# A change to a kernel

A Trainium2 kernel in raw Bass. Each change is traced through the code before it is run; then its result is given, and at the end why.

## The inputs

From the reference program:

~~~python
D_MODEL = 1024
BATCH = 1
SEQ = 512
DEPTH = 2
DEC_BATCH = 8
DEC_SEQ = 8
PAST_LEN = 4096
PAGE_SIZE = 128
N_MIXERS = 2
N_LAYERS_A = (DEPTH + 1) // 2
N_LAYERS_B = DEPTH // 2
PLE_DIM = 256
CONV_W = 4
D_RNN = 1536
N_BLOCKS_A = 6
BLOCK_A = D_RNN // N_BLOCKS_A
LRU_C = 8.0
INNER_M = 2 * D_MODEL
N_HEADS_M = 4
HEAD_DIM_M = INNER_M // N_HEADS_M
QKV_BLOCK = 4
N_QKV_BLOCKS = INNER_M // QKV_BLOCK
CHUNK_M = 64
D_FF = ((8 * D_MODEL + 3 * 256 - 1) // (3 * 256)) * 256
EPS = 1e-6
kernel_name = "hybrid_rglru_mlstm_decoder_step"
~~~

The reference program's inputs, by name, type and shape:

~~~text
x_prompt: float32 [1, 512, 1024]
x_sample: float32 [8, 8, 1024]
state_rglru_conv: float32 [1, 8, 3, 1536]
state_rglru_h: float32 [1, 8, 1536]
state_mlstm_conv: float32 [1, 8, 3, 2048]
state_mlstm_C: float32 [1, 8, 4, 512, 512]
state_mlstm_n: float32 [1, 8, 4, 512]
state_mlstm_m: float32 [1, 8, 4]
p_prompt: float32 [2, 1, 512, 256]
p_sample: float32 [2, 8, 8, 256]
norm_mix: float32 [2, 1024]
norm_ffn: float32 [2, 1024]
norm_final: float32 [1024]
rg_w_in: float32 [1, 1024, 3072]
rg_conv_w: float32 [1, 4, 1536]
rg_conv_b: float32 [1, 1536]
rg_w_r: float32 [1, 6, 256, 256]
rg_b_r: float32 [1, 1536]
rg_w_i: float32 [1, 6, 256, 256]
rg_b_i: float32 [1, 1536]
rg_lambda: float32 [1, 1536]
rg_w_out: float32 [1, 1536, 1024]
ml_w_in: float32 [1, 1024, 4096]
ml_conv_w: float32 [1, 4, 2048]
ml_conv_b: float32 [1, 2048]
ml_w_q: float32 [1, 512, 4, 4]
ml_w_k: float32 [1, 512, 4, 4]
ml_w_v: float32 [1, 512, 4, 4]
ml_w_gates: float32 [1, 6144, 8]
ml_b_gates: float32 [1, 8]
ml_norm: float32 [1, 2048]
ml_w_out: float32 [1, 2048, 1024]
ffn_w_up: float32 [2, 1024, 5632]
ffn_w_down: float32 [2, 2816, 1024]
ple_w_proj: float32 [2, 256, 1024]
ple_w_gate: float32 [2, 1024, 1024]
ple_b_gate: float32 [2, 1024]
~~~

## The kernel

This version passes the check below. Parts that the changes do not touch are left out, as marked.

~~~python
import itertools
from contextlib import ExitStack, contextmanager
import concourse.bass as bass
from concourse import mybir
F32 = mybir.dt.float32
F32R = mybir.dt.float32r
ALU = mybir.AluOpType
ACT = mybir.ActivationFunctionType
ds = bass.ds
P = 128
D_MODEL, SEQ, DEC_B, DEC_S = 1024, 512, 8, 8
N_STOK = DEC_B * DEC_S
GROUP_T = N_STOK // 2
T = SEQ + N_STOK
# ... lines 15 to 18 left out
HEADS, HD = 4, 512
CX, CR, CI, CF = D_MODEL // P, D_RNN // P, INNER // P, D_FF // P
GROUPS = [(0, 8), (8, 8), (16, 6)]
EPS = 1e-6
# ... lines 23 to 30 left out
RING = 4
FIRST = 1
# ... lines 33 to 39 stand in the diff
STATE_JOBS = 4
X_PAIRS_DONE = 6 * CX // 2
# ... lines 42 to 56 left out
def head_order(h):
    tail = [("u2", UNIT_BANKS), ("ds", (1,)), ("pv2", (2,)), ("pv3", (3,)), ("n0", (0,)), ("u3", UNIT_BANKS), ("den", (2,)),
            ("u4", UNIT_BANKS), ("cp0", (3,)), ("hp", (2,)), ("u5", UNIT_BANKS), ("cp1", (1,)), ("u6", UNIT_BANKS), ("cp2", (2,)),
# ... lines 60 to 67 stand in the diff
    return [("qt", UNIT_BANKS), ("qs", (0,)), ("ks", (1,)), ("v0", (2,)), ("v1", (3,)), ("kt", UNIT_BANKS), ("vs", (0, 1)), ("v2", (2,)),
            ("hn", (3,)), ("st", (4, 5)), ("v3", (2,)), ("v4", (3,)), ("sc0", (1,)), ("u0", UNIT_BANKS), ("sc13", (2,)), ("sc2s", (3,)),
            ("u1", UNIT_BANKS), ("r0", (1,)), ("r1", (2,)), ("r2", (3,)), ("r3", (1,)), ("pv0", (2,)), ("pv1", (3,))] + tail
PIECES = [(h - 1 if name == "hn" else h, name, banks) for h in range(HEADS) for name, banks in head_order(h)] + [(HEADS - 1, "hn", (4,))]
BANKS = {(h, name): banks for h, name, banks in PIECES}
DONE = {(h, name): i + 1 for i, (h, name, _) in enumerate(PIECES)}
DIAG_USED = [max(DONE[h, name] for name in ("v4", "qt", "qs", "kt", "ks", "vs")) for h in range(HEADS)]
def at(h, name):
    return BANKS[h, name][0]
FREED = {(h, name, b): sum(b in banks for _, _, banks in PIECES[:i + 1])
# ... lines 78 to 80 left out
class Tally:
    looped = None
    def __init__(self, step=1):
        self.step, self.at, self.k, self.j, self.per = step, 0, 0, None, 0
    def adv(self, n=1):
        if self.j is None:
            assert Tally.looped is None, "a tally that the loop doesn't know"
            self.at += n
        else:
            self.k += n
        return self.now()
    def now(self):
        if self.j is None or not self.per:
            return (self.at + self.k) * self.step
        return self.j * (self.per * self.step) + (self.at + self.k) * self.step
# ... lines 96 to 108 left out
def hybrid_trunk(nc, I, O):
    ctx = ExitStack()
    with ctx:
        def sb_in(stack, name, shape, dt=F32):
            return stack.enter_context(nc.sbuf_tensor(name, shape, dt))
# ... lines 114 to 116 left out
        def sem(name, credit=0):
            s = ctx.enter_context(nc.semaphore(name))
            credits[id(s)] = credit
            return s
# ... lines 121 to 129 left out
        SQUARE_SUM = sb("SQUARE_SUM", [P, 2, T])
        SQUARES = sb("SQUARES", [P, 2, T])
# ... lines 132 to 136 left out
        EPS_COL = sb("EPS_COL", [P, 1])
# ... lines 138 to 157 left out
        def above(stack, name, kb):
# ... lines 159 to 167 stand in the diff
            above(pr, "weightsr", 24 + 36 + 36 + 36)
# ... lines 169 to 188 left out
        with ExitStack() as p0:
# ... lines 190 to 197 left out
            TANH_T = sb_in(p0, "TANH_T", [P, 2, T])
# ... lines 199 to 217 left out
        with ExitStack() as p2:
# ... lines 219 to 228 left out
            K_T = sb_in(p2, "K_T", [P, 4, T])
            Q_T = sb_in(p2, "Q_T", [P, 4, T])
# ... lines 231 to 240 left out
            EXP_ROW = sb_in(p2, "EXP_ROW", [HEADS, T])
# ... lines 242 to 249 left out
        EXP_NEG_M, DEN, SCALE_F = SQUARE_SUM[:, 0, :], SQUARE_SUM[:, 1, :], SQUARES[:, 1, :]
# ... lines 251 to 255 left out
        ROWS_KEPT = nc.dram_tensor("rows_kept", [HEADS, 2 * T + N_STOK], F32).ap()
        def old_w(h):
            return rows_of[h % 2][:, 2, :]
        ps = ctx.enter_context(nc.psum_tensor("ps", [P, 8, 512], F32))
# ... lines 260 to 270 left out
        act_step, dve_step, pool_step = sem("act_step"), sem("dve_step"), sem("pool_step")
# ... lines 272 to 293 left out
        piece_done = sem("piece_done")
        bank_freed = [sem(f"bank{i}_freed") for i in range(8)]
        wbd_ready, sel_ready, v_stack_in, k_stack_in = sem("wbd_ready"), sem("sel_ready"), sem("v_stack_in"), sem("k_stack_in")
# ... lines 297 to 302 stand in the diff
        c_loaded = [sem(f"c_loaded{i}") for i in range(CSLOTS)]
        c_stored = [sem(f"c_stored{i}", 16 * FIRST) for i in range(CSLOTS)]
        sd_ready, h_done = sem("sd_ready"), sem("h_done")
# ... lines 306 to 314 left out
        RB = RSTD[:, :].rearrange("p (h n) -> p h n", h=2).unsqueeze(1).broadcast_to([P, 2, 2, HALF_T])
# ... lines 316 to 324 left out
        def _(sp):
# ... lines 326 to 329 left out
            def slab(src):
# ... lines 331 to 334 left out
                sp.dma_start(W_RAW[:, s], src).then_inc(raw_loaded[s], 16)
# ... lines 336 to 339 left out
            def rg_slab(src, own, dve_own):
# ... lines 341 to 346 left out
                sp.dma_start(W_RAW[:, s], src).then_inc(raw_loaded[s], 16)
# ... lines 348 to 378 left out
            def ffn(layer):
                up, down = I["ffn_w_up"][layer], I["ffn_w_down"][layer]
                for g0, gn in GROUPS:
# ... lines 382 to 385 left out
                    ks = gn // 2
# ... lines 387 to 426 left out
            def store_c(n):
# ... lines 428 to 430 left out
                for bank in (4 + 2 * half, 5 + 2 * half):
                    sp.wait_ge(bank_freed[bank], FREED[h, f"u{u}", bank])
                sp.dma_start(O["ml_C_s"][0, b:b + 2, h, kc * P:kc * P + P, :].rearrange("b p v -> p b v"),
                             C_HALVES[:, slot]).then_inc(c_stored[slot], 16)
            def store_cp(h, half):
                for kc in (2 * half, 2 * half + 1):
                    bank = BANKS[h, f"cp{kc}"][0]
                    sp.wait_ge(bank_freed[bank], FREED[h, f"cp{kc}", bank])
                sp.dma_start(O["ml_C_p"][0, 0, h, 256 * half:256 * half + 256, :].rearrange("(k p) v -> p k v", p=P),
                             C_PROMPT[:, 2 * half:2 * half + 2, :]).then_inc(cp_stored[half], 16)
            def spread_rows(h):
                for name in ("den", "ds"):
                    bank = at(h - 1, name)
                    sp.wait_ge(bank_freed[bank], FREED[h - 1, name, bank])
                sp.wait_ge(piece_done, DONE[h - 1, "ds"])
                sp.dma_start(PROBS[:, 0:SEQ], ROWS_KEPT[h:h + 1, 0:SEQ].broadcast_to([P, SEQ])).then_inc(rows_spread, 16)
                sp.dma_start(EXP_NEG_M[:, 0:SEQ], ROWS_KEPT[h:h + 1, T:T + SEQ].broadcast_to([P, SEQ])).then_inc(rows_spread, 16)
                for k, c0 in enumerate((SEQ, T + SEQ, 2 * T)):
                    sp.dma_start(rows_of[h % 2][:, k, :], ROWS_KEPT[h:h + 1, c0:c0 + N_STOK].broadcast_to([P, N_STOK])).then_inc(rows_spread, 16)
            sp.wait_ge(slab_used, lo_t.now() + DVE_SLABS + 2 * RING)
# ... lines 451 to 453 left out
            sp.dma_start(ROWS_KEPT[:, 0:T], MAX_ROW[:, :]).then_inc(rows_stored, 16)
# ... lines 455 to 460 stand in the diff
                    if n == HALVES - 2:
                        for slot in RAW_SLOTS:
# ... lines 463 to 509 left out
        def _(pool):
            slabs, step, conv_t, sq_t, misc = Tally(), Tally(), Tally(), Tally(), Tally()
# ... lines 512 to 514 left out
            def split_lo():
# ... lines 516 to 521 left out
                pool.tensor_tensor(W_LO[:, s], W_RAW[:, s], W_HI[:, s].bitcast(F32), ALU.subtract).then_inc(lo_ready, 1)
            def clear_acc():
                pool.memset(SQUARE_SUM[:, :, :], 0.0).then_inc(acc_clear, 1)
            def add_sq():
                pool.wait_ge(sq_ready, sq_t.adv())
                pool.tensor_tensor(SQUARE_SUM[:, :, :], SQUARE_SUM[:, :, :], SQUARES[:, :, :], ALU.add).then_inc(acc_ready, 1)
# ... lines 528 to 530 left out
            pool.wait_ge(pool_step, step.adv())
# ... lines 532 to 540 left out
            pool.memset(EPS_COL[:, :], EPS).then_inc(const_ready, 1)
            pool.wait_ge(const_ready, 1)
            def keep(t, pattern, base, mult):
                pool.affine_select(out=t, in_=t, compare_op=ALU.is_ge, fill=0.0, base=base, pattern=pattern,
                                   channel_multiplier=mult).then_inc(pool_step, 1)
                pool.wait_ge(pool_step, step.adv())
# ... lines 547 to 558 left out
            def rg_pads(c0):
                pool.tensor_copy(
                    XB_PAD[:, :, XB0:XB0 + DEC_B * SEG].rearrange("p m (b t) -> p m b t", b=DEC_B)[:, :, :, 0:TAIL],
                    RG_STATE_IN[:, ds(c0, 2), 0:24].rearrange("p m (b t) -> p m b t", b=DEC_B)).then_inc(pads_ready, 1)
# ... lines 563 to 611 left out
            def ffn(gh=G_HI, gl=G_LO):
                for g, (g0, gn) in enumerate(GROUPS):
# ... lines 614 to 618 left out
                    ks = gn // 2
# ... lines 620 to 642 left out
            def link(ins):
                ins.then_inc(pool_step, 1)
                pool.wait_ge(pool_step, step.adv())
# ... lines 646 to 704 left out
            def v_stack(h):
                for g in range(2):
                    t0 = SEQ + g * GROUP_T
# ... lines 708 to 712 left out
            def key_tokens(h):
                bank = at(h, "ks")
                pool.wait_ge(bank_freed[bank], FREED[h, "ks", bank])
                for g in range(2):
                    t0 = SEQ + g * GROUP_T
# ... lines 718 to 764 left out
        def _(act):
            slabs, step, sq_t, misc, jobs = Tally(), Tally(), Tally(), Tally(), Tally()
# ... lines 767 to 770 left out
            def link(ins):
                ins.then_inc(act_step, 1)
                act.wait_ge(act_step, step.adv())
# ... lines 774 to 786 left out
            def prep(c0, gain, hi, norm=True):
                act.wait_ge(x_ready, xr.adv())
                stand_alone(act)
                for m in range(2):
                    if gain is None:
                        ins = act.activation(hi[:, ds(c0 + m, 1), :], X[:, ds(c0 + m, 1), :], ACT.Copy)
                    else:
                        ins = act.activation(hi[:, ds(c0 + m, 1), :], X[:, ds(c0 + m, 1), :], ACT.Copy,
                                             scale=VECS1[:, ds(gain + c0 + m, 1)])
# ... lines 796 to 802 left out
            def std(s):
                uses[s].adv()
                act.wait_ge(misc_done, misc.adv() + FIRST)
                act.activation(RSTD[:, :].rearrange("p (h n) -> p h n", h=2), ps[:, 4 * s:4 * s + 2, 0:HALF_T], ACT.Sqrt,
                               bias=EPS_COL[:, :], scale=1.0 / D_MODEL).then_inc(psum_freed[s], 1)
# ... lines 808 to 940 left out
            def ffn(last_out, gh):
                for g, (g0, gn) in enumerate(GROUPS):
                    with loop(act, gn // 2, {**split_per(8), jobs: 8, uses[0]: 1, uses[1]: 1, blk: 1}) as j:
# ... lines 944 to 955 left out
                        act.activation(gh[:, ds(2 * j, 2), :], GATED[:, :, :], ACT.Copy).then_inc(y_hi, 1)
                    ks = gn // 2
# ... lines 958 to 968 left out
            def ple(layer, P_HI, P_PROJ, gain, dst, acc0):
                act.wait_ge(misc_done, misc.adv() + FIRST)
                act.activation(P_HI[:, :, 0:SEQ], ps[:, 0:4:2, 0:SEQ], ACT.Copy)
                act.activation(P_HI[:, :, SEQ:T], ps[:, 1:4:2, 0:N_STOK], ACT.Copy).then_inc(pt_hi, 1)
                uses[0].adv()
                for m in range(4):
# ... lines 975 to 978 left out
                    act.activation(pair4(P_PROJ[:, 2 * m:2 * m + 2, :]), psum4(s), ACT.Copy).then_inc(psum_freed[s], 1)
                act.wait_ge(acc_clear, acc0)
                def body(j):
                    for m in range(2):
# ... lines 983 to 988 left out
                        act.wait_ge(x_ready, xr.now())
# ... lines 990 to 994 left out
                        if dst is None:
                            act.wait_ge(x_ready, xr.adv())
                            act.wait_ge(acc_ready, sq_t.adv() - 1)
                            act.activation(SQUARES[:, :, :], X[:, ds(4 * j + 2 * m, 2), :], ACT.Square).then_inc(sq_ready, 1)
# ... lines 999 to 1010 left out
            def ml_pads(n):
                if n:
                    act.wait_ge(conv_done, RG_N + n + FIRST)
                act.activation(XM_PAD[:, :, XB0:XB0 + DEC_B * SEG].rearrange("p m (b t) -> p m b t", b=DEC_B)[:, :, :, 0:TAIL],
                               ML_CONV_IN[:, 2 * n:2 * n + 2, :].rearrange("p m (b t) -> p m b t", b=DEC_B), ACT.Copy).then_inc(pads_ready, 1)
            def value(h, i):
                n, bank = TOKEN_TILES[i][1], at(h, f"v{i}")
                act.wait_ge(piece_done, DONE[h, f"v{i}"])
                act.activation(V_ROWS[0:n, i, :], ps[0:n, bank, :], ACT.Copy).then_inc(bank_freed[bank], 1)
            ml_pads(0)
            for n in range(8):
# ... lines 1022 to 1030 left out
                act.activation(ms, samples[:, :, :, TAIL:SEG], ACT.Copy).then_inc(xm_copied, 1)
                act.activation(ML_CONV_OUT[:, 2 * n:2 * n + 2, 0:24].rearrange("p m (b t) -> p m b t", b=DEC_B), samples[:, :, :, DEC_S:SEG], ACT.Copy)
                act.activation(ML_CONV_OUT[:, 2 * n:2 * n + 2, 24:27], XM_PAD[:, :, XB0 - TAIL:XB0], ACT.Copy).then_inc(tails_out, 1)
# ... lines 1034 to 1043 left out
            def query(h, c):
                bank = BANKS[h, "qt"][c]
                act.wait_ge(piece_done, DONE[h, "qt"])
                act.activation(Q_T[:, c, 0:SEQ], ps[:, bank, :], ACT.Copy).then_inc(bank_freed[bank], 1)
            def sample_columns(h, name, t):
                bank = at(h, name)
                act.wait_ge(piece_done, DONE[h, name])
                act.activation(t[:, :, SEQ:T], ps[:, bank, 0:4 * N_STOK].rearrange("p (c t) -> p c t", c=4), ACT.Copy)\
                    .then_inc(bank_freed[bank], 1)
            def value_stack(h):
                b0 = at(h, "vs")
                act.wait_ge(piece_done, DONE[h, "vs"])
# ... lines 1056 to 1059 left out
            def key_stack(h):
                act.wait_ge(piece_done, DONE[h, "st"])
                act.wait_ge(lo_rows, 1)
                for g, bank in enumerate(BANKS[h, "st"]):
                    ins = act.activation(KW_STACK[:, g, :], ps[:, bank, :], ACT.Copy, scale=LO_ROWS[:, 0:1])
                ins.then_inc(kw_hi, 1)
            def exps_(h):
                act.wait_ge(e_ready, h + 1)
                act.activation(PROBS[:, :], PROBS[:, :], ACT.Exp, scale=-1.0)
                act.activation(own_probs[h % 2], own_probs[h % 2], ACT.Exp, scale=-1.0).then_inc(exp_done, 1)
            def weighted_keys(h):
                for i in range(4):
                    bank = at(h, f"r{i}")
                    act.wait_ge(piece_done, DONE[h, f"r{i}"])
                    act.activation(K_WEIGHTED[:, i, :], ps[:, bank, :], ACT.Copy, scale=KEY_COLS[:, i, h + 4:h + 5])\
                        .then_inc(bank_freed[bank], 1)
            def prompt_values(h, v):
                bank = at(h, f"pv{v}")
                act.wait_ge(piece_done, DONE[h, f"pv{v}"])
                act.activation(XC[:, 4 * h + v, 0:SEQ], ps[:, bank, :], ACT.Copy).then_inc(bank_freed[bank], 1)
            def sample_values(h, g):
                act.wait_ge(piece_done, DONE[h, f"n{g}"])
                act.activation(NUM_ROWS[:, g, :], ps[:, 0, :], ACT.Copy).then_inc(bank_freed[0], 1)
            def squares(h):
                act.wait_ge(bank_freed[at(h, "pv3")], FREED[h, "pv3", at(h, "pv3")])
                act.activation(Q_T[:, :, 0:SEQ], XC[:, 4 * h:4 * h + 4, 0:SEQ], ACT.Square).then_inc(squares_p, 1)
            def prompt_state(h, kc):
                bank = at(h, f"cp{kc}")
                act.wait_ge(piece_done, DONE[h, f"cp{kc}"])
                if h:
                    act.wait_ge(cp_stored[kc // 2], 16 * h)
                act.activation(C_PROMPT[:, kc, :], ps[:, bank, :], ACT.Copy).then_inc(bank_freed[bank], 1)
# ... lines 1092 to 1098 stand in the diff
                act.activation(N_PROMPT[:, h, :], ps[:, bank, 0:4], ACT.Copy).then_inc(bank_freed[bank], 1)
                prompt_state(h, 3)
# ... lines 1101 to 1103 left out
                act.wait_ge(piece_done, DONE[h, "nt"])
                act.activation(XC[:, 4 * h:4 * h + 4, SEQ:T], ps[:, bank, 0:4 * N_STOK].rearrange("p (v t) -> p v t", v=4), ACT.Copy)\
                    .then_inc(bank_freed[bank], 1)
                act.wait_ge(bank_freed[bank], FREED[h, "nt", bank])
                act.activation(N_Q[:, :, :], XC[:, 4 * h:4 * h + 4, SEQ:T], ACT.Square).then_inc(squares_s, 1)
            def gains(m):
# ... lines 1110 to 1115 stand in the diff
            link(act.activation(ABS_F[:, 0:P], IDENT[0:HEADS, :], ACT.Exp))
            act.wait_ge(f_ready, 1)
# ... lines 1118 to 1127 stand in the diff
                t0 = SEQ + g * GROUP_T
                for c in range(4):
                    ins = act.activation(
# ... lines 1131 to 1137 stand in the diff
            link(act.activation(KEY_W_ROW[:, :], KEY_W_ROW[:, :], ACT.Exp))
            for g in range(2):
                ins = act.activation(
                    KEY_W_STACK[:, g, :].rearrange("p (j r t) -> p j r t", j=4, r=4)[:, :, 0:3, :],
# ... lines 1142 to 1147 stand in the diff
                    act.wait_ge(piece_done, DONE[0, "sel2"])
                    act.activation(SAMPLE_ROWS[:, :, :], ps[:, bank, 0:3 * N_STOK].rearrange("p (k t) -> p k t", k=3), ACT.Copy)\
# ... lines 1150 to 1158 stand in the diff
                    sample_columns(h, "ks", K_T)
                    sample_columns(h, "qs", Q_T)
                    query(h, 2)
                    query(h, 3)
# ... lines 1163 to 1166 left out
                    key_stack(h)
# ... lines 1168 to 1178 left out
                sample_values(h, 0)
# ... lines 1180 to 1185 stand in the diff
                prompt_state(h, 2)
                sample_values(h, 1)
                sample_end(h)
            for slot in HI_SLOTS:
# ... lines 1190 to 1192 left out
            for g in range(2):
# ... lines 1194 to 1197 left out
                with loop(act, 2, {**split_per(8), jobs: 8, uses[0]: 1, uses[1]: 1, blk: 2}) as j:
                    for m in range(2):
# ... lines 1200 to 1208 left out
                        act.activation(B_HI[:, ds(4 * j + 2 * m, 2), :], GATED[:, :, :], ACT.Copy).then_inc(y_hi, 1)
# ... lines 1210 to 1230 left out
        def _(dve):
            step, misc, jobs, hi_t, blk = Tally(), Tally(), Tally(), Tally(), Tally()
            uses = [Tally(), Tally()]
            ys = Tally()
            def link(ins):
                ins.then_inc(dve_step, 1)
                dve.wait_ge(dve_step, step.adv())
# ... lines 1238 to 1273 left out
            def rstd(s):
                dve.wait_ge(psum_freed[s], uses[s].adv())
                misc.adv()
                dve.reciprocal(RSTD[:, :], RSTD[:, :]).then_inc(std_ready, 1)
# ... lines 1278 to 1288 left out
            for dst, src in ((VECS1[:, :], ps[:, 4, 0:P]), (VECS2[:, 0:120], ps[:, 4, P:P + 120]),
# ... lines 1290 to 1293 left out
                ins.then_inc(dve_step, 1)
                step.adv()
            uses[1].adv()
            dve.wait_ge(dve_step, step.now())
# ... lines 1298 to 1362 left out
            def rg_scan(b):
# ... lines 1364 to 1367 left out
                vp, vs = tight(TANH_T)
# ... lines 1369 to 1415 left out
            def add_to_x(n_slabs, s, c0, ready):
                dve.wait_ge(slab_used, jobs.adv(n_slabs) + 2 * RING)
                xx = pair4(X[:, ds(c0, 2), :])
                dve.tensor_tensor(xx, xx, psum4(s), ALU.add).then_inc(psum_freed[s], 1)
# ... lines 1420 to 1428 left out
            def ffn(hi, lo):
                for g, (g0, gn) in enumerate(GROUPS):
# ... lines 1431 to 1443 left out
                    ks = gn // 2
# ... lines 1445 to 1451 left out
            def ple(layer, P_HI, P_LO, P_PROJ, gain, hi, lo):
# ... lines 1453 to 1462 left out
                with loop(dve, 2, {jobs: 8, uses[0]: 1, uses[1]: 1, hi_t: 0 if hi is None else 2, step: 2,
                                   xf: 2 if hi is None else 0}) as j:
                    for m in range(2):
# ... lines 1466 to 1470 left out
                        dve.tensor_tensor(X[:, ds(c0, 2), :], X[:, ds(c0, 2), :], GATE[:, :, :], ALU.add).then_inc(x_ready, 1)
# ... lines 1472 to 1505 left out
            def k_stack_lo(h):
                dve.wait_ge(kw_hi, h + 1)
                for g, bank in enumerate(BANKS[h, "st"]):
                    k = KW_STACK[:, g, :]
                    dve.tensor_tensor(k, ps[:, bank, :], k.bitcast(F32), ALU.add).then_inc(bank_freed[bank], 1)
            def key(h, c):
                bank = BANKS[h, "kt"][c]
                dve.wait_ge(piece_done, DONE[h, "kt"])
                dve.tensor_copy(K_T[:, c, 0:SEQ], ps[:, bank, :]).then_inc(bank_freed[bank], 1)
# ... lines 1515 to 1517 left out
            link(dve.memset(RUN_MASK[:, :], 1.0))
# ... lines 1519 to 1525 stand in the diff
            pg = ps[:, 2:4, 0:HALF_T]
            dve.wait_ge(wgr_loaded, 16 * 14)
# ... lines 1528 to 1541 stand in the diff
            link(dve.tensor_tensor(A_ROW[:, :], I_ROW[:, :], B_SUM[:, :], ALU.subtract))
            link(dve.tensor_copy(A_START[:, :], A_ROW[:, :]))
            dve.tensor_scalar(A_START[:, 0:1], A_ROW[:, 0:1], 0.0, None, ALU.max)
            link(dve.tensor_tensor(A_START[:, SEQ:T:DEC_S], A_ROW[:, SEQ:T:DEC_S], M_OLD[:, :], ALU.max))
            link(dve.tensor_tensor_scan(MAX_ROW[:, :], RUN_NEG[:, :], A_START[:, :], 0.0, ALU.add, ALU.max))
            link(dve.tensor_tensor(M_ROW[:, :], B_SUM[:, :], MAX_ROW[:, :], ALU.add))
# ... lines 1548 to 1550 left out
            bc8 = lambda t: t.unsqueeze(2).broadcast_to([HEADS, DEC_B, DEC_S])
            dve.tensor_tensor(b8(OLD_W_ROW[:, :]), bc8(M_OLD[:, :]), b8(MAX_ROW[:, SEQ:T]), ALU.subtract)
            dve.tensor_scalar(KEY_W_ROW[:, 0:SEQ], A_ROW[:, 0:SEQ], MAX_ROW[:, SEQ - 1:SEQ], None, ALU.subtract)
# ... lines 1554 to 1569 stand in the diff
                ins.then_inc(h_done, 1)
            def decay_exponents(h):
                if h == 0:
                    bank = at(0, "sel0")
                    dve.wait_ge(piece_done, DONE[0, "sel0"])
                    for i in range(4):
                        ins = dve.tensor_scalar(PROBS[:, PROBS_AT[i]:PROBS_AT[i + 1]], ps[:, bank, i * P:SEQ], KEY_COLS[:, i, h:h + 1], 0.0,
                                                ALU.subtract, ALU.max)
                    ins.then_inc(bank_freed[bank], 1)
# ... lines 1579 to 1585 stand in the diff
                    link(ins)
                    link(dve.tensor_scalar(PROBS[:, 0:SEQ], PROBS[:, 0:SEQ], KEY_COLS[:, 0, h:h + 1], 0.0, ALU.subtract, ALU.max))
                dve.tensor_scalar(own_probs[h % 2], rows_of[h % 2][0:N_STOK, 0, :], KEY_COLS[0:N_STOK, 4, h:h + 1], 0.0, ALU.subtract, ALU.max)\
                    .then_inc(e_ready, 1)
            def old_queries(h):
                bank = at(h, "qs")
                dve.wait_ge(bank_freed[bank], FREED[h, "qs", bank])
                q_old = Q_OLD[:, :, :, 0:DEC_S]
                dve.tensor_tensor(q_old, Q_T[:, :, SEQ:T].rearrange("p k (b t) -> p k b t", b=DEC_B),
                                  old_w(h).rearrange("p (b t) -> p b t", b=DEC_B).unsqueeze(1).broadcast_to([P, 4, DEC_B, DEC_S]), ALU.mult)\
                    .then_inc(q_old_ready, 1)
            def old_sums(h):
                q_old = Q_OLD[:, :, :, 0:DEC_S]
                dve.tensor_tensor(KEY_SEL[:, :, :], SEL_B[:, :].unsqueeze(1).broadcast_to([P, 2, 4]),
# ... lines 1600 to 1604 left out
            def scores(h, name, i, c0):
                bank = at(h, name)
                dve.wait_ge(piece_done, DONE[h, name])
                p = PROBS[:, PROBS_AT[i]:PROBS_AT[i + 1]]
                return dve.tensor_tensor(p, p, ps[:, bank, c0:c0 + SEQ - i * P], ALU.mult)
            def first_scores(h):
                dve.wait_ge(masked, h + 1)
                scores(h, "sc0", 0, 0).then_inc(bank_freed[at(h, "sc0")], 1)
            def more_scores(h):
                scores(h, "sc13", 1, 0)
                scores(h, "sc13", 3, 384).then_inc(bank_freed[at(h, "sc13")], 1)
                scores(h, "sc2s", 2, 0)
                dve.tensor_tensor(own_probs[h % 2], own_probs[h % 2], ps[0:N_STOK, at(h, "sc2s"), 2 * P:2 * P + N_STOK], ALU.mult)\
                    .then_inc(bank_freed[at(h, "sc2s")], 1)
            def update(h, u):
                g, kc = divmod(u, 4)
                dve.wait_ge(piece_done, DONE[h, f"u{u}"])
                for j in range(4):
                    b, slot = 4 * g + j, (2 * UNITS * h + 2 * u + j // 2) % CSLOTS
                    c = C_HALVES[:, slot, j % 2, :]
                    dve.scalar_tensor_tensor(c, c, old_w(h)[:, DEC_S * b + DEC_S - 1:DEC_S * b + DEC_S], ps[:, 4 + j, :], ALU.mult, ALU.add)\
                        .then_inc(bank_freed[4 + j], 1)
            def key_sums(h):
                for i in range(4):
                    bank = at(h, f"r{i}")
                    dve.wait_ge(bank_freed[bank], FREED[h, f"r{i}", bank])
                link(dve.tensor_tensor(SUMS[:, 0:SEQ], K_WEIGHTED[:, 0, :], K_WEIGHTED[:, 1, :], ALU.add))
                link(dve.tensor_tensor(SUMS[:, 0:SEQ], SUMS[:, 0:SEQ], K_WEIGHTED[:, 2, :], ALU.add))
                dve.tensor_tensor(SUMS[:, 0:SEQ], SUMS[:, 0:SEQ], K_WEIGHTED[:, 3, :], ALU.add).then_inc(k_sums, 1)
            def add_squares(h, sq, ready, out):
                dve.wait_ge(ready, h + 1)
                link(dve.tensor_tensor(sq[:, 0], sq[:, 0], sq[:, 1], ALU.add))
                link(dve.tensor_tensor(sq[:, 0], sq[:, 0], sq[:, 2], ALU.add))
# ... lines 1638 to 1643 stand in the diff
                dbank, bank = bank, at(h, "ds")
                dve.wait_ge(piece_done, DONE[h, "ds"])
                link(dve.scalar_tensor_tensor(DEN[:, SEQ:T], ps[:, bank, 0:N_STOK], -1.0, rows_of[h % 2][:, 1, :], ALU.mult, ALU.max))
                dve.tensor_tensor(DEN[:, SEQ:T], ps[:, bank, 0:N_STOK], DEN[:, SEQ:T], ALU.max)
                nt = N_SAMPLES[:, :, h, :].rearrange("p b k -> p k b")
                link(dve.tensor_tensor(nt, nt, old_w(h)[:, DEC_S - 1:N_STOK:DEC_S].unsqueeze(1).broadcast_to([P, 4, DEC_B]), ALU.mult))
# ... lines 1650 to 1659 stand in the diff
            dve.tensor_copy(KEY_WEIGHTS[:, :, :], ps[:, bank, 40:48].rearrange("p (g h) -> p g h", g=2))
            dve.tensor_copy(KEY_COLS[0:N_STOK, 4, :], ps[0:N_STOK, bank, 32:40]).then_inc(bank_freed[bank], 1)
            dve.wait_ge(bank_freed[bank], FREED[0, "cols", bank])
            dve.wait_ge(lo_rows, 1)
            dve.tensor_scalar(V_NEG[:, :, :], KEY_WEIGHTS[:, :, :], LO_ROWS[:, 1:2], None, ALU.mult).then_inc(v_neg, 1)
# ... lines 1665 to 1670 stand in the diff
                    more_scores(0)
# ... lines 1672 to 1674 left out
                else:
                    for c in range(4):
                        key(h, c)
# ... lines 1678 to 1681 left out
                    k_stack_lo(h)
# ... lines 1683 to 1692 left out
                update(h, 3)
# ... lines 1694 to 1702 stand in the diff
                update(h, 6)
# ... lines 1704 to 1756 left out
            dve.reciprocal(RSTD_COLS[0:N_STOK, 4:5], RSTD_COLS[0:N_STOK, 4:5]).then_inc(std_ready, 1)
# ... lines 1758 to 1769 left out
        def _(pe):
# ... lines 1771 to 1853 left out
            def ffn(hi, lo, gh, gl, acc, xn0):
                for g, (g0, gn) in enumerate(GROUPS):
# ... lines 1856 to 1861 left out
                    ks = gn // 2
# ... lines 1863 to 1928 left out
            def projection(h, name):
                if h:
                    pe.wait_ge(wbd_ready, h + 1)
                take(h, f"{name}t")
                for c in range(4):
                    for j in range(4):
                        rows = slice(32 * j, 32 * j + 32)
                        ins = pe.matmul(ps[32 * c:32 * c + 32, UNIT_BANKS[j], :], QKV_DIAG[rows, "qk".index(name), c, rows], XC[rows, 4 * h + c, 0:SEQ],
                                        start=True, stop=True)
                done(h, f"{name}t", ins)
# ... lines 1939 to 1952 left out
            def broadcast(name, row):
                pe.wait_ge(sel_ready, 1)
                take(0, name)
                done(0, name, pe.matmul(ps[:, at(0, name), :], HEAD_SEL[:, :], row[:, 0:SEQ], start=True, stop=True))
# ... lines 1957 to 1978 left out
            def first_scores(h):
                for name in ("qt", "kt"):
                    for bank in BANKS[h, name]:
                        pe.wait_ge(bank_freed[bank], FREED[h, name, bank])
# ... lines 1983 to 1988 left out
            def scores_2s(h):
# ... lines 1990 to 1992 left out
                for name in ("qs", "ks"):
                    pe.wait_ge(bank_freed[at(h, name)], FREED[h, name, at(h, name)])
# ... lines 1995 to 1997 left out
            def unit(h, u):
# ... lines 1999 to 2011 left out
                if u == 0:
                    for name in ("st", "vs"):
                        for bank in BANKS[h, name]:
                            pe.wait_ge(bank_freed[bank], FREED[h, name, bank])
# ... lines 2016 to 2020 left out
            def weighted(h, v, between=None):
                bank = at(h, f"pv{v}")
                if v == 0:
                    for name in ("sc0", "sc13", "sc2s"):
                        pe.wait_ge(bank_freed[at(h, name)], FREED[h, name, at(h, name)])
# ... lines 2026 to 2067 left out
            def state_and_numerators(h):
# ... lines 2069 to 2071 left out
                for v in range(4):
# ... lines 2073 to 2075 left out
                    if v == 0:
                        take(h, "nt")
                        pe.wait_ge(bank_freed[0], FREED[h, "n1", 0])
# ... lines 2079 to 2092 left out
            pe.wait_ge(psum_freed[0], uses[0].now())
            gates(XM, CI, (0, 4, 8), xm_copied)
            pe.wait_ge(psum_freed[1], uses[1].now())
# ... lines 2096 to 2099 left out
            projection(0, "q")
            done(0, "gates", gates(XC, 0, (12,), xc_silu))
            sample_projection(0, "q")
            take(0, "gate_rows")
            pe.wait_ge(gate_sel, 1)
# ... lines 2105 to 2112 stand in the diff
            value_stack(0)
            take(0, "cols")
            pe.wait_ge(rows_ready, 1)
            for i, (t0, n) in enumerate(TOKEN_TILES):
                for k, t in enumerate((A_ROW, KEY_W_ROW)):
                    pe.transpose(ps[0:n, 0, i * 8 + 4 * k:i * 8 + 4 * k + 4], t[:, t0:t0 + n], IDENT[0:4, 0:4])
            for g in range(2):
                ins = pe.transpose(ps[:, 0, 40 + 4 * g:44 + 4 * g], KEY_W_STACK[:, g, :], IDENT[0:4, 0:4])
            done(0, "cols", ins)
# ... lines 2122 to 2128 stand in the diff
                    for i in range(4):
                        key_rows(0, i)
# ... lines 2131 to 2133 left out
                else:
                    projection(h, "q")
# ... lines 2136 to 2139 left out
                    projection(h, "k")
# ... lines 2141 to 2170 left out
            def states():
# ... lines 2172 to 2180 left out
                pe.wait_ge(bank_freed[at(HEADS - 1, "ds")], FREED[HEADS - 1, "ds", at(HEADS - 1, "ds")])
                pe.wait_ge(bank_freed[at(HEADS - 1, "cn")], FREED[HEADS - 1, "cn", at(HEADS - 1, "cn")])
# ... lines 2183 to 2186 left out
            for g in range(2):
                if g:
                    states()
                if g == 0:
                    for b in range(4):
                        pe.wait_ge(bank_freed[b], max(n for (_, _, at), n in FREED.items() if at == b))
                    job(0, 4, chunks(A_HI, A_LO), lambda i: pe.wait_ge(xn_ready, 16 + i + 1))
                    square_sum(HEADS - 1, "hn", HALF_T, N_STOK, N_Q[:, 0, :], sums_s)
                    pe.wait_ge(bank_freed[7], FREED[HEADS - 1, "u7", 7])
# ... lines 2196 to 2231 left out
~~~

## The check

Each version is built for the chip and then run in the instruction-level simulator with its race detector on. The run must end, and the outputs must be finite and agree with the reference within bounds. A version can fail by a data race, a semaphore race, a deadlock, NaN or inf, wrong values, a read of memory that it has not written, or a refusal by the build. The simulator fills memory that was never written with NaN and refuses most reads of bytes that still belong to an earlier tile.

## Change 1, to the kernel above

~~~diff
--- before.py
+++ after.py
@@ -33,7 +33,7 @@
 UNITS = 8
 CSLOTS = 6
 HALVES = 2 * UNITS * HEADS
-RAW_SLOTS, HI_SLOTS, LO_SLOTS = (0, 1), (2, 3), (4, 5)
+HI_SLOTS, LO_SLOTS, RAW_SLOTS = (0, 1), (2, 3), (4, 5)
 STATES_STORED = [16 * (1 + len(range(slot, HALVES, CSLOTS))) for slot in range(CSLOTS)]
 UNIT_BANKS = (4, 5, 6, 7)
 ROWS_LOADED = 16 * 16
@@ -60,8 +60,8 @@
             ("n1", (0,)), ("u7", UNIT_BANKS), ("cn", (3,)), ("cp3", (1,)), ("nt", (3,))]
     if h == 0:
         return [("v0", (4,)), ("v1", (5,)), ("v2", (6,)), ("v3", (7,)), ("v4", (0,)), ("qt", UNIT_BANKS), ("gates", (2, 3)),
-                ("qs", (1,)), ("gate_rows", (2, 3)), ("ks", (0,)), ("kt", UNIT_BANKS), ("sc0", (2,)), ("st", (4, 5)), ("sc13", (3,)),
-                ("vs", (6, 7)), ("cols", (0,)), ("sel0", (4,)), ("sel2", (5,)), ("sc2s", (1,)), ("sel1", (0,)), ("u0", UNIT_BANKS),
+                ("qs", (1,)), ("gate_rows", (2, 3)), ("kt", UNIT_BANKS), ("ks", (0,)), ("sc0", (2,)), ("st", (4, 5)), ("sc13", (3,)),
+                ("vs", (6, 7)), ("cols", (0,)), ("sel0", (1,)), ("sel2", (0,)), ("sc2s", (1,)), ("u0", UNIT_BANKS),
                 ("r0", (2,)), ("r1", (3,)), ("r2", (1,)), ("r3", (2,)), ("pv0", (3,)), ("u1", UNIT_BANKS), ("pv1", (1,))] \
             + [(name, {"ds": (2,), "pv2": (3,), "pv3": (1,), "den": (3,), "cp0": (1,), "hp": (3,), "cp1": (2,), "cp2": (3,), "cn": (1,),
                        "cp3": (2,), "nt": (1,)}.get(name, banks)) for name, banks in tail]
@@ -159,9 +159,9 @@
             sb_in(stack, name, [P, kb * 256])
         kb36 = [P, CX, T]
         with ExitStack() as pw:
-            W_RAW = sb_in(pw, "W_RAW", [P, 4, 2, 256])
             W_HI = sb_in(pw, "W_HI", [P, 4, 2, 256], F32R)
             W_LO = sb_in(pw, "W_LO", [P, 4, 2, 256], F32R)
+            W_RAW = sb_in(pw, "W_RAW", [P, 4, 2, 256])
         with ExitStack() as pc:
             C_HALVES = sb_in(pc, "C_HALVES", [P, CSLOTS, 2, HD])
         with ExitStack() as pr:
@@ -297,6 +297,7 @@
         q_old_ready, nq_ready, e_ready = sem("q_old_ready"), sem("nq_ready"), sem("e_ready")
         exp_done, masked = sem("exp_done"), sem("masked")
         v_stack_hi, kw_hi, k_sums = sem("v_stack_hi"), sem("kw_hi"), sem("k_sums")
+        den_squared = sem("den_squared")
         v_neg, rows_stored, rows_spread = sem("v_neg"), sem("rows_stored"), sem("rows_spread")
         squares_p, squares_s, sums_p, sums_s = sem("squares_p"), sem("squares_s"), sem("sums_p"), sem("sums_s")
         cp_stored = [sem("cp_stored0"), sem("cp_stored1")]
@@ -455,6 +456,7 @@
             sp.dma_start(ROWS_KEPT[:, T:2 * T], EXP_ROW[:, :]).then_inc(rows_stored, 16)
             sp.dma_start(ROWS_KEPT[:, 2 * T:2 * T + N_STOK], OLD_W_ROW[:, :]).then_inc(rows_stored, 16)
             sp.wait_ge(rows_stored, 48)
+            sp.dma_start(EXP_NEG_M[:, 0:SEQ], ROWS_KEPT[0:1, T:T + SEQ].broadcast_to([P, SEQ])).then_inc(rows_spread, 16)
             for h in range(HEADS):
                 for v in range(2 * UNITS):
                     n = 2 * UNITS * h + v
@@ -1092,7 +1094,12 @@
             def root_mean(h, name, t0, n):
                 bank = at(h, name)
                 act.wait_ge(bank_freed[bank], FREED[h, name, bank])
-                act.activation(SCALE_F[:, t0:t0 + n], SCALE_F[:, t0:t0 + n], ACT.Sqrt, bias=EPS_COL[:, :], scale=1.0 / HD).then_inc(sd_ready, 1)
+                act.activation(SCALE_F[:, t0:t0 + n], SCALE_F[:, t0:t0 + n], ACT.Sqrt).then_inc(sd_ready, 1)
+            def square_denominators(h):
+                for name in ("den", "ds"):
+                    bank = at(h, name)
+                    act.wait_ge(bank_freed[bank], FREED[h, name, bank])
+                act.activation(SCALE_F, DEN, ACT.Square, scale=EPS ** 0.5).then_inc(den_squared, 1)
             def sample_end(h):
                 bank = at(h, "cn")
                 act.wait_ge(piece_done, DONE[h, "cn"])
@@ -1110,6 +1117,8 @@
                 for c in range(2 * m, 2 * m + 2):
                     ins = act.activation(A_HI[:, c, :], X[:, c, :], ACT.Copy, scale=VECS1[:, G_MIX + 8 + c:G_MIX + 9 + c])
                 ins.then_inc(xn_hi, 1)
+            query(0, 0)
+            query(0, 1)
             act.wait_ge(piece_done, DONE[0, "gates"])
             for hf in range(2):
                 act.activation(SUMS[:, hf * HALF_T:hf * HALF_T + HALF_T], ps[:, 2 + hf, 0:HALF_T], ACT.Copy).then_inc(bank_freed[2 + hf], 1)
@@ -1118,10 +1127,8 @@
             link(act.activation(ABS_F[:, :], F_ROW[:, :], ACT.Abs))
             link(act.activation(ABS_F[:, :], ABS_F[:, :], ACT.Exp, scale=-1.0))
             act.activation(ABS_F[:, :], ABS_F[:, :], ACT.Ln, bias=1.0).then_inc(ln_ready, 1)
-            act.wait_ge(piece_done, DONE[0, "kt"])
-            bank = BANKS[0, "kt"][3]
-            act.activation(K_T[:, 3, 0:SEQ], ps[:, bank, :], ACT.Copy).then_inc(bank_freed[bank], 1)
             sample_columns(0, "ks", K_T)
+            sample_columns(0, "qs", Q_T)
             bank = at(0, "ks")
             act.wait_ge(bank_freed[bank], FREED[0, "ks", bank])
             for g in range(2):
@@ -1131,7 +1138,6 @@
                         K_TOKENS[:, g, c, :].rearrange("p (j r t) -> p j r t", j=4, r=4),
                         K_T[:, c, t0:t0 + GROUP_T].rearrange("p (j t) -> p j t", j=4).unsqueeze(2).broadcast_to([P, 4, 4, DEC_S]), ACT.Copy)
             ins.then_inc(k_stack_in, 1)
-            key_stack(0)
             act.wait_ge(t1_ready, 1)
             act.activation(EXP_ROW[:, :], M_ROW[:, :], ACT.Exp, scale=-1.0)
             act.activation(OLD_W_ROW[:, :], OLD_W_ROW[:, :], ACT.Exp)
@@ -1142,6 +1148,7 @@
                     KEY_W_ROW[:, SEQ + g * GROUP_T:SEQ + g * GROUP_T + GROUP_T].rearrange("p (j t) -> p j t", j=4)
                     .unsqueeze(2).broadcast_to([HEADS, 4, 3, DEC_S]), ACT.Copy)
             ins.then_inc(rows_ready, 1)
+            key_stack(0)
             for h in range(HEADS):
                 if h == 0:
                     bank = at(0, "sel2")
@@ -1150,9 +1157,6 @@
                         .then_inc(bank_freed[bank], 1)
                     value_stack(0)
                     exps_(0)
-                    bank = at(0, "sel1")
-                    act.wait_ge(piece_done, DONE[0, "sel1"])
-                    act.activation(EXP_NEG_M[:, 0:SEQ], ps[:, bank, :], ACT.Copy).then_inc(bank_freed[bank], 1)
                 else:
                     query(h, 0)
                     query(h, 1)
@@ -1180,6 +1184,7 @@
                 squares(h)
                 if h == HEADS - 1:
                     gains(3)
+                square_denominators(h)
                 prompt_state(h, 0)
                 prompt_state(h, 1)
                 root_mean(h, "hp", 0, SEQ)
@@ -1519,7 +1524,7 @@
             dve.memset(RUN_MASK[:, 0:1], 0.0)
             link(dve.memset(RUN_MASK[:, SEQ:T:DEC_S], 0.0))
             dve.tensor_scalar(RUN_NEG[:, :], RUN_MASK[:, :], 1.0, -NEG, ALU.subtract, ALU.mult)
-            for c in range(4):
+            for c in range(2, 4):
                 bank = BANKS[0, "qt"][c]
                 dve.wait_ge(piece_done, DONE[0, "qt"])
                 dve.tensor_copy(Q_T[:, c, 0:SEQ], ps[:, bank, :]).then_inc(bank_freed[bank], 1)
@@ -1528,14 +1533,11 @@
             dve.wait_ge(piece_done, DONE[0, "gate_rows"])
             link(dve.tensor_copy(F_ROW[:, :].rearrange("p (h n) -> p h n", h=2), pg[32:36]))
             dve.tensor_scalar(F_ROW[:, :], F_ROW[:, :], GATE_BIAS[:, 1:2], None, ALU.add).then_inc(f_ready, 1)
+            for c in range(4):
+                key(0, c)
             dve.tensor_scalar(I_ROW[:, :].rearrange("p (h n) -> p h n", h=2), pg[0:4], GATE_BIAS[:, 0:1], None, ALU.add).then_inc(bank_freed[2], 1)
             dve.wait_ge(bank_freed[2], FREED[0, "gate_rows", 2])
             dve.nop().then_inc(bank_freed[3], 1)
-            for c in range(3):
-                key(0, c)
-            bank = at(0, "qs")
-            dve.wait_ge(piece_done, DONE[0, "qs"])
-            dve.tensor_copy(Q_T[:, :, SEQ:T], ps[:, bank, 0:4 * N_STOK].rearrange("p (c t) -> p c t", c=4)).then_inc(bank_freed[bank], 1)
             dve.wait_ge(ln_ready, 1)
             link(dve.scalar_tensor_tensor(LOG_F[:, :], F_ROW[:, :], 0.0, ABS_F[:, :], ALU.min, ALU.subtract))
             link(dve.tensor_tensor_scan(B_SUM[:, :], RUN_MASK[:, :], LOG_F[:, :], 0.0, ALU.mult, ALU.add))
@@ -1554,16 +1556,16 @@
             dve.tensor_tensor(b8(KEY_W_ROW[:, SEQ:T]), b8(A_ROW[:, SEQ:T]), bc8(MAX_ROW[:, SEQ + DEC_S - 1:T:DEC_S]),
                               ALU.subtract).then_inc(t1_ready, 1)
             dve.tensor_scalar(HEAD_SEL[:, :], ONES[0:HEADS, :], IDENT[0:HEADS, 0:1], None, ALU.mult).then_inc(sel_ready, 1)
-            k_stack_lo(0)
             def square_mean(h, name, c0, t0, n):
                 bank = at(h, name)
                 dve.wait_ge(piece_done, DONE[h, name])
-                dve.tensor_tensor(SCALE_F[:, t0:t0 + n], SCALE_F[:, t0:t0 + n], ps[:, bank, c0:c0 + n], ALU.mult).then_inc(bank_freed[bank], 1)
+                dve.wait_ge(den_squared, h + 1)
+                scale = SCALE_F[:, t0:t0 + n]
+                dve.scalar_tensor_tensor(scale, ps[:, bank, c0:c0 + n], 1.0 / HD, scale, ALU.mult, ALU.add).then_inc(bank_freed[bank], 1)
             def normalise(h, t0, n, rooted):
                 dve.wait_ge(sd_ready, rooted)
                 scale = SCALE_F[:, t0:t0 + n]
                 link(dve.reciprocal(scale, scale))
-                link(dve.tensor_tensor(scale, scale, DEN[:, t0:t0 + n], ALU.mult))
                 for c in range(4 * h, 4 * h + 4):
                     ins = dve.scalar_tensor_tensor(XC[:, c, t0:t0 + n], XC[:, c, t0:t0 + n], VECS2[:, C_MN + c:C_MN + c + 1], scale,
                                                    ALU.mult, ALU.mult)
@@ -1579,7 +1581,7 @@
                     dve.wait_ge(bank_freed[bank], FREED[h, "sel0", bank])
                     dve.wait_ge(bank_freed[at(0, "sel2")], FREED[h, "sel2", at(0, "sel2")])
                 else:
-                    dve.wait_ge(rows_spread, 80 * h)
+                    dve.wait_ge(rows_spread, 16 + 80 * h)
                     for i in (1, 2, 3):
                         ins = dve.tensor_scalar(PROBS[:, PROBS_AT[i]:PROBS_AT[i + 1]], PROBS[:, i * P:SEQ], KEY_COLS[:, i, h:h + 1], 0.0,
                                                 ALU.subtract, ALU.max)
@@ -1638,6 +1640,8 @@
                 dve.tensor_tensor(sq[:, 0], sq[:, 0], sq[:, 3], ALU.add).then_inc(out, 1)
             def denominators(h):
                 bank = at(h, "den")
+                if h == 0:
+                    dve.wait_ge(rows_spread, 16)
                 dve.wait_ge(piece_done, DONE[h, "den"])
                 link(dve.scalar_tensor_tensor(DEN[:, 0:SEQ], ps[:, bank, :], -1.0, EXP_NEG_M[:, 0:SEQ], ALU.mult, ALU.max))
                 dve.tensor_tensor(DEN[:, 0:SEQ], ps[:, bank, :], DEN[:, 0:SEQ], ALU.max).then_inc(bank_freed[bank], 1)
@@ -1650,10 +1654,6 @@
                 dve.tensor_tensor(nt, nt, ps[:, bank, N_STOK:N_STOK + 32].rearrange("p (k b) -> p k b", k=4), ALU.add).then_inc(bank_freed[bank], 1)
                 dve.wait_ge(bank_freed[bank], FREED[h, "ds", bank])
                 dve.wait_ge(bank_freed[dbank], FREED[h, "den", dbank])
-            def inverses():
-                link(dve.reciprocal(DEN, DEN))
-                dve.tensor_tensor(SCALE_F, DEN, DEN, ALU.mult).then_inc(dve_step, 1)
-                step.adv()
             bank = at(0, "cols")
             dve.wait_ge(piece_done, DONE[0, "cols"])
             dve.tensor_copy(KEY_COLS[:, 0:4, :], ps[:, bank, 0:32].rearrange("p (i g) -> p i g", g=8))
@@ -1665,6 +1665,7 @@
             for h in range(HEADS):
                 if h == 0:
                     decay_exponents(0)
+                    k_stack_lo(0)
                     v_stack_lo(0)
                     old_queries(0)
                     first_scores(0)
@@ -1694,9 +1695,7 @@
                 add_squares(h, Q_T[:, :, 0:SEQ], squares_p, sums_p)
                 denominators(h)
                 update(h, 4)
-                inverses()
                 update(h, 5)
-                dve.wait_ge(dve_step, step.now())
                 square_mean(h, "hp", 0, 0, SEQ)
                 if h == HEADS - 1:
                     xn_lo(2, G_MIX + 8, A_HI, A_LO)
@@ -2105,8 +2104,8 @@
             for hf in range(2):
                 ins = pe.matmul(ps[0:36, 2 + hf, 0:HALF_T], GATE_SEL[:, :], SUMS[:, hf * HALF_T:hf * HALF_T + HALF_T], start=True, stop=True)
             done(0, "gate_rows", ins)
+            projection(0, "k")
             sample_projection(0, "k")
-            projection(0, "k")
             first_scores(0)
             sample_key_rows(0)
             scores_13(0)
@@ -2122,7 +2121,6 @@
             broadcast("sel0", MAX_ROW)
             sample_broadcasts()
             scores_2s(0)
-            broadcast("sel1", EXP_ROW)
             for h in range(HEADS):
                 if h == 0:
                     unit(0, 0)
~~~

### Trace

1. The diff, hunk by hunk.
   - Slot names: HI (0,1), LO (2,3), RAW (4,5) of `C_HALVES`.
   - Head 0 piece table: `kt` before `ks`; `sel0` to bank 1, `sel2` to bank 0, `sel1` gone.
   - `W_RAW` is allocated after `W_HI` and `W_LO`.
   - New semaphore `den_squared`.
   - SP: a DMA of row 0 into `EXP_NEG_M`, on `rows_spread`.
   - ACT: `root_mean` without bias and scale; new `square_denominators`; `query(0,0)` and `query(0,1)`; `kt` chunk 3 dropped; `qs` added; `key_stack(0)` later; `sel1` copy dropped.
   - DVE: Q chunks 2 and 3 only; four keys before `I_ROW`; `qs` copy dropped; `k_stack_lo(0)` later; `square_mean` and `normalise` rewritten; `inverses` dropped; new `rows_spread` targets.
   - PE: `projection(0, "k")` before its sample form; `sel1` broadcast dropped.

2. Do slot numbers still match addresses? Each weight tensor is 4·2·256·4 = 8192 bytes per partition. One `C_HALVES` slot is 2·512·4 = 4096 bytes. HI covers slots 0,1, LO 2,3 and RAW 4,5, in the new allocation order. The total stays 24 KiB. With HALVES = 64, the last uses are n=58,59 in slots 4,5; n=60,61 in 0,1; n=62,63 in 2,3. The SP test at n = 62 now names slots whose last users are 58 and 59, older than the former 60 and 61. `STATES_STORED` is computed per slot, so the counts follow. LO now has the youngest users, 62 and 63. The lines that wait for LO are left out.

3. Does the PE order match the new table? PE issues v0..v4, qt, gates, qs, gate_rows, kt, ks, sc0, st, sc13, vs, cols, sel0, sel2, sc2s, u0. The table lists the same order, so `DONE` numbers stay right. `DIAG_USED` takes a maximum and is indifferent to the kt/ks swap.

4. Bank chains in head 0.
   - Bank 1: qs, sel0, sc2s. ACT frees qs in `sample_columns(0, "qs", Q_T)`, DVE frees sel0 in `decay_exponents(0)`, DVE frees sc2s in `more_scores(0)`.
   - Bank 0: v4, ks, cols, sel2. ACT frees ks, DVE frees cols, ACT frees sel2.
   - Banks 4 and 5: qt, kt, st, u0. Banks 6 and 7: qt, kt, vs, u0.
   
   Every piece has one release per bank. Does `FREED` meet the wrong release where two engines share a semaphore? The next piece is only written after the previous one is freed, so increments on one bank are chained. DVE's later wait for the qs count in `old_queries` is already exceeded by sel0, which itself followed qs. It closes.

5. Can head 0 deadlock? PE kt needs all four qt banks: ACT frees chunks 0,1 before it waits for gates, and DVE frees 2,3 before gate_rows. DVE writes `F_ROW`, raises `f_ready`, then waits for kt, which needs none of banks 2 and 3. It then frees gate_rows, which lets sc0 and sc13 go. ACT after `ln_ready` waits for ks, which PE reaches after kt. ACT then copies qs, already produced, builds `K_TOKENS`, and raises `k_stack_in` for st. Neither `vs` nor `cols` needs st freed. ACT does the row exponents on `t1_ready`, raises `rows_ready`, and only then runs `key_stack(0)`. PE needs `rows_ready` for cols, and st was issued before that. DVE frees cols, and PE makes sel0 and sel2. DVE waits for sel2's release in `decay_exponents(0)`; ACT reaches it after `key_stack(0)`, which needs st and `lo_rows`. Then `k_stack_lo(0)` finds `kw_hi` at 1. Formerly sel0 sat in bank 4 and needed st freed first; now it does not, so moving `k_stack_lo(0)` behind `decay_exponents(0)` makes no cycle.

6. Are moved reads and writes covered? ACT writes Q_T chunks 0,1 after `DONE[0, "qt"]`, and PE `first_scores` waits for every qt and kt release. Sample columns of Q_T come from ACT; `old_queries` and `scores_2s` wait for the qs release. K_T chunk 3 comes from DVE and is released in `key`. Earlier tenants of Q_T's bytes are in omitted lines; ACT's own activations for the eight convolution pairs precede these writes.

7. The DMA into `EXP_NEG_M`. It follows `rows_stored` at 48, so all three DRAM rows have landed, as the Trainium skill's DMA page requires for a dependent DMA. Could it hit a live `SQUARE_SUM`? `EXP_ROW` comes from ACT after `t1_ready`, deep in the mixer, when the norm that used `SQUARE_SUM` has been consumed. The only printed reader in head 0 is `denominators(0)`, behind `rows_spread` ≥ 16.

8. `rows_spread` values: 16 once, then 5·16 = 80 per head. Targets are 96, 176, 256 for h = 1, 2, 3, equal to `16 + 80 * h`. Can `spread_rows(1)` satisfy the wait for 16? It waits for head 0's den and ds releases, which follow that wait on DVE. `spread_rows(2)` waits for head 1's denominators, after DVE's wait for 96. No mixed increments.

9. The algebra. Before: 1/(den·sqrt(S/(HD·den²) + eps)). Now ACT gives (sqrt(eps)·den)² = eps·den², DVE adds S/HD, ACT takes the root, DVE inverts: 1/sqrt(S/HD + eps·den²). These are equal. The dropped multiply by DEN in `normalise` goes with this. Could den² overflow? den includes exp(-m), and m = B + max of (I - B) is at least the current input gate, so den is moderate.

10. Ordering of SCALE_F and DEN. ACT reads DEN after both den and ds releases. The sample half of DEN has no increment of its own, but a later DVE instruction carries the ds release, with a linked instruction between; the Trainium skill describes the VectorE queue as strict FIFO. DVE reads SCALE_F only after `den_squared` ≥ h+1. DEN is rewritten in head h+1 after DVE met that wait. Does ACT overwrite SCALE_F while the sample `normalise(h-1)` still reads it? The old `normalise` also read DEN, which `denominators(h)` rewrites, so it had to precede `denominators(h)` on DVE. ACT waits for the releases made there. It closes.

11. Can `square_denominators` block? ACT reaches it after `squares(h)`. PE den needs the bank of pv2, freed by ACT already; n0 was freed by `sample_values(h, 0)`; the banks of u3 need only DVE updates. DVE makes sums, then denominators, without needing cp0. ACT then squares, and DVE updates 4 and 5 before waiting for hp. PE cp1 needs u5, which needs update 4. There is no cycle. The removed `dve_step` increment, `step.adv()` and `step.now()` wait leave together.

12. Legality. The new `scalar_tensor_tensor` has one PSUM input and one SBUF input, fp32 out to SBUF. Square and Sqrt use SBUF operands of 576 columns or fewer. All names are defined before use.

13. Weighing. No fault was found in printed lines. The riskiest new access is ACT's whole-row write of SCALE_F while sample columns of the previous head were in use; the releases in `denominators` close it. What remains open is the hidden LO slot wait and the earlier tenants of Q_T. The forecast is a pass.

Verdict before the run: it passes the check (chance of passing: 80 in 100).

### Result

The version passed the check. It also gave the right result on a Trainium2 chip.

## Why change 1 passed

A near version deadlocked:

~~~text
DeadlockException: Deadlock detected!
simulate(): machine quiescent with 54 timeline(s) still parked — deadlock:
  core 0 I-13242: parked on SemWait { wait: SyncWait { sync_type: semaphore, id: 171, ant_name: Some("bank4_freed"), wait_mode: sem_ge_imm, wait_value: Some(4), wait_reg: None }, receive_overhead_ns: 29 }
  core 0 I-2754: parked on SemWait { wait: SyncWait { sync_type: semaphore, id: 182, ant_name: Some("exp_done"), wait_mode: sem_ge_imm, wait_value: Some(1), wait_reg: None }, receive_overhead_ns: 35 }
[cut]
~~~

From that version to this one (the hunks that bear on the fault; 5 others are left out):

~~~diff
--- before.py
+++ after.py
@@ -62,5 +62,5 @@
         return [("v0", (4,)), ("v1", (5,)), ("v2", (6,)), ("v3", (7,)), ("v4", (0,)), ("qt", UNIT_BANKS), ("gates", (2, 3)),
                 ("qs", (1,)), ("gate_rows", (2, 3)), ("kt", UNIT_BANKS), ("ks", (0,)), ("sc0", (2,)), ("st", (4, 5)), ("sc13", (3,)),
-                ("vs", (6, 7)), ("cols", (0,)), ("sel0", (4,)), ("sel2", (5,)), ("sc2s", (1,)), ("sel1", (0,)), ("u0", UNIT_BANKS),
+                ("vs", (6, 7)), ("cols", (0,)), ("sel0", (1,)), ("sel2", (0,)), ("sc2s", (1,)), ("u0", UNIT_BANKS),
                 ("r0", (2,)), ("r1", (3,)), ("r2", (1,)), ("r3", (2,)), ("pv0", (3,)), ("u1", UNIT_BANKS), ("pv1", (1,))] \
             + [(name, {"ds": (2,), "pv2": (3,), "pv3": (1,), "den": (3,), "cp0": (1,), "hp": (3,), "cp1": (2,), "cp2": (3,), "cn": (1,),
~~~

The riskiest move is `k_stack_lo(0)`, which now stands after `decay_exponents(0)` on DVE. It alone releases banks 4 and 5 of head 0's `st`.

`decay_exponents(0)` first waits for `DONE[0, "sel0"]`, so PE must produce `sel0` with `st` still unreleased. The line that keeps this right is `("sel0", (1,)), ("sel2", (0,))`. Bank 1 is released by ACT's copy of `qs`, and bank 0 by DVE's copies of `cols`. Neither release needs `k_stack_lo(0)`.

The near version kept `("sel0", (4,)), ("sel2", (5,))` with the same DVE order. Bank 4 there served `v0`, `qt`, `kt` and `st`, so `sel0` needs four releases. That matches the parked `bank4_freed` with `wait_value: Some(4)`. The fourth release stood behind DVE's wait for `sel0`, which closes the cycle.

`exp_done` at 1 is a consequence: `exps_(0)` waits for `e_ready`, raised at the end of `decay_exponents(0)`. The message names no engines, so giving the first wait to PE is likely.

The rule comes from the code: a queue runs in order, so a release may not stand behind a wait for a piece that needs that release.

The trace in hindsight. Step 5 decided it: it saw that `sel0` left bank 4 and that the later `k_stack_lo(0)` therefore makes no cycle.

Step 4 is false in "Banks 4 and 5: qt, kt, st, u0" and "Banks 6 and 7: qt, kt, vs, u0". Each of these banks first serves one of `v0` to `v3`. On bank 4 `st` is therefore the fourth piece, as the wait value 4 agrees.

Step 10 inferred the place of the sample `normalise` from the old code, since its call is left out. Steps 2 and 6 left the LO slot wait and Q_T's earlier tenants open. The simulator's pass settles these for its run, and the chip's right result shows no harm there.

To carry over. When a bank's release moves later on an engine's queue, list the waits now in front of it and check that no piece they wait for needs that release.
